# A change to a kernel

A Trainium2 kernel in Tile. Each change is traced through the code before it is run; then its result is given, and at the end why.

## The inputs

From the reference program:

~~~python
D_MODEL = 1024
BATCH = 1
SEQ = 256
DEPTH = 2
GRID_W = 64
CTX_LEN = 256
EPS = 1e-6
ROPE_BASE = 10000.0
SSM_HEADS = 16
SSM_HEAD_DIM = 64
SSM_INNER = SSM_HEADS * SSM_HEAD_DIM
SSM_GROUPS = 2
SSM_STATE = 128
SSM_CONV = 5
SSM_CHUNK = 128
SSM_CONV_DIM = SSM_INNER + 2 * SSM_GROUPS * SSM_STATE
SWA_Q_HEADS = 8
SWA_KV_HEADS = 2
SWA_HEAD_DIM = 128
SWA_WINDOW = 128
SWA_BLOCK = 128
MLA_HEADS = 8
MLA_Q_RANK = 384
MLA_KV_RANK = 256
MLA_NOPE = 128
MLA_ROPE = 64
MLA_QK = MLA_NOPE + MLA_ROPE
MLA_V = 128
MLA_Q_BLOCK = 128
N_BRANCH = 3
FFN_HIDDEN = -(-8 * D_MODEL // (3 * 256)) * 256
IN_WIDTHS = (
    SSM_CONV_DIM,
    2 * SSM_HEADS,
    SWA_KV_HEADS * SWA_HEAD_DIM,
    SWA_KV_HEADS * SWA_HEAD_DIM,
    MLA_KV_RANK,
    MLA_ROPE,
    SSM_INNER,
    SWA_Q_HEADS * SWA_HEAD_DIM,
    MLA_Q_RANK,
    N_BRANCH * D_MODEL,
)
N_KV_SPLITS = 6
KV_COLS = sum(IN_WIDTHS[:N_KV_SPLITS])
IN_COLS = sum(IN_WIDTHS)
kernel_name = 'hybrid_ssd_swa_mla_dit_block'
~~~

The reference program's inputs, by name, type and shape:

~~~text
x: float32 [1, 256, 1024]
c: float32 [1, 1024]
ctx: float32 [1, 256, 1024]
c_ctx: float32 [1024]
w_mod: float32 [2, 1024, 6144]
b_mod: float32 [2, 6144]
norm1_g: float32 [2, 1024]
norm2_g: float32 [2, 1024]
w_in: float32 [2, 1024, 7904]
ssm_conv_w: float32 [2, 5, 1536]
ssm_conv_b: float32 [2, 1536]
ssm_dt_bias: float32 [2, 2, 16]
ssm_a_log: float32 [2, 2, 16]
ssm_d: float32 [2, 16]
ssm_norm_g: float32 [2, 1024]
swa_q_norm_g: float32 [2, 128]
swa_k_norm_g: float32 [2, 128]
swa_sink: float32 [2, 8]
mla_q_lat_g: float32 [2, 384]
mla_kv_lat_g: float32 [2, 256]
w_mla_uq: float32 [2, 384, 1536]
w_mla_ukv: float32 [2, 256, 2048]
mla_q_norm_g: float32 [2, 192]
mla_k_norm_g: float32 [2, 192]
w_p_ssm: float32 [2, 1024, 1024]
w_p_swa: float32 [2, 1024, 1024]
w_p_mla: float32 [2, 1024, 1024]
w_out: float32 [2, 1024, 1024]
w_ffn_in: float32 [2, 1024, 5632]
w_ffn_out: float32 [2, 2816, 1024]
~~~

## The kernel

This version passes the check below. Parts that the changes do not touch are left out, as marked.

~~~python
import math
from contextlib import ExitStack
from itertools import chain
import numpy as np
import concourse.bass as bass
import concourse.tile as tile
from concourse import mybir
F32 = mybir.dt.float32
F32R = mybir.dt.float32r
BF16 = mybir.dt.bfloat16
AF = mybir.ActivationFunctionType
ALU = mybir.AluOpType
AX = mybir.AxisListType
PSUM = bass.MemoryType.PSUM
DRAM = bass.MemoryType.DRAM
P = 128
D = 1024
KT = 8
SEQ = 256
CTX = 256
DEPTH = 2
EPS = 1e-6
HID = 2816
HT = HID // P
NH = 8
NSSM = 16
NEG = -1.0e30
SWA_SCALE = 128 ** -0.5
MLA_SCALE = 192 ** -0.5
WB = 1024
NU = 74
NRAW = 4
NHI = 3
AHEAD = 200
LAG = 1
R = (2, 4, 6)
F_MOD = (1.5, 0.1)
F_SSM = (6.0, 6.0)
F_SWA = (((5, 0), (4, 1.3)), ((5, 0), (4, 1.3)))
F_MLA = (((1.5, 2.6), (1.5, 2.6), (1.5, 2.6), (4.6, 0)), ((1.5, 2.6), (1.5, 2.6), (1.5, 2.6), (4.6, 0)))
def weave(main, *fills):
    acc = [0.0] * len(fills)
    for x in main:
        for i, fill in enumerate(fills):
            acc[i] += x[i] if isinstance(x, tuple) else x or 0
            while acc[i] > 0:
                c = next(fill, 1e9) or 0.3
                acc[i] -= abs(c)
                if c < 0:
                    break
def drain(gen):
    for _ in gen:
        pass
class Kern:
    def __init__(self, tc, nc, d, es):
        self.tc, self.nc, self.d, self.es = tc, nc, d, es
        self.n = 0
        self.c = es.enter_context(tc.tile_pool(name="const", bufs=1))
        self.lp = es.enter_context(tc.tile_pool(name="layer", bufs=1))
        self.sm = es.enter_context(tc.tile_pool(name="small", bufs=3))
        self.w = es.enter_context(tc.tile_pool(name="wts", bufs=2))
        self.u = es.enter_context(tc.tile_pool(name="units", bufs=NU))
        self.pp = es.enter_context(tc.tile_pool(name="psum", bufs=4, space=PSUM))
        self.dr = es.enter_context(tc.tile_pool(name="scr", bufs=1, space=DRAM))
    def nm(self, s):
        self.n += 1
        return f"{s}_{self.n}"
    def U(self, dt=F32, name="u"):
        return self.u.tile([P, 512], dt, tag="u", name=self.nm(name))
    def HL(self, name, n=512):
        if n == 512:
            return self.U(F32R, name + "h"), self.U(F32R, name + "l")
        t = self.U(F32R, name)
        return t[:, 0:256], t[:, 256:512]
    def S(self, shape, tag, dt=F32, bufs=None):
        return self.sm.tile(list(shape), dt, tag=tag, name=self.nm(tag), bufs=bufs)
    def PS(self, tag):
        return self.pp.tile([P, 512], F32, tag=tag, name=self.nm(tag), bufs={"mm": 4, "s": 2, "t": 2}[tag])
    def wraw(self, src, n):
        raw = self.w.tile([P, WB], F32, tag="raw", name=self.nm("raw"), bufs=NRAW)
        self.nc.sync.dma_start(raw[:, :n], src)
        return raw
    def wsplit(self, src, n):
        nc = self.nc
        raw = self.wraw(src, n)
        hi = self.w.tile([P, WB], F32R, tag="hi", name=self.nm("hi"), bufs=NHI)
        lo = self.w.tile([P, WB], F32R, tag="lo", name=self.nm("lo"), bufs=NHI)
        with self.tc.high_priority(AHEAD):
            nc.scalar.activation(hi[:, :n], raw[:, :n], AF.Copy)
            nc.vector.tensor_tensor(lo[:, :n], raw[:, :n], hi[:, :n].bitcast(F32), ALU.subtract)
        return hi, lo
    def mm3(self, out, a, b, start, stop):
        mm = self.nc.tensor.matmul
        mm(out, a[0], b[0], start=start, stop=False)
        mm(out, a[0], b[1], start=False, stop=False)
        mm(out, a[1], b[0], start=False, stop=stop)
    def hilo(self, hi, lo, src, scale=None):
        nc = self.nc
        if scale is None:
            nc.scalar.activation(hi, src, AF.Copy)
            nc.vector.tensor_tensor(lo, src, hi.bitcast(F32), ALU.subtract)
        else:
            nc.scalar.activation(hi, src, AF.Identity, scale=scale)
            nc.vector.scalar_tensor_tensor(lo, src, scale, hi.bitcast(F32), ALU.mult, ALU.subtract)
    def rsqrt(self, out, v):
        self.nc.gpsimd.tensor_tensor(out, v, self.mhalf[:, 0 : v.free_size()], ALU.pow)
    def setup(self):
        nc, d, c = self.nc, self.d, self.c
        def load(name, shape, pool=None, dt=F32, src=None):
            t = (pool or c).tile(list(shape), dt, name="c_" + name)
            nc.scalar.dma_start(t, d[name] if src is None else src)
            return t
        self.cT = load("cT", [P, KT, 2])
        self.crowd = [self.U(name="crow") for _ in range(2)]
        for j in range(2):
            nc.scalar.dma_start(self.crowd[j][0:2, :], d["crow"][:, j * 512 : j * 512 + 512])
        self.ident = load("ident", [P, P])
        self.ones = c.tile([P, P], F32, name="ones")
        nc.gpsimd.memset(self.ones, 1.0)
        self.mhalf = c.tile([P, 32], F32, name="mhalf")
        nc.gpsimd.memset(self.mhalf, -0.5)
        th = self.S([P, KT, 2], "cth")
        self.cs = c.tile([P, KT, 2], F32, name="cs")
        nc.scalar.activation(th, self.cT, AF.Tanh, scale=0.5)
        nc.vector.scalar_tensor_tensor(self.cs, th, 1.0, self.cT, ALU.add, ALU.mult)
        nc.vector.tensor_scalar(self.cs, self.cs, 0.5, None, ALU.mult)
        for t in self.crowd:
            th = self.U(name="cth")
            nc.scalar.activation(th[0:2, :], t[0:2, :], AF.Tanh, scale=0.5)
            nc.vector.scalar_tensor_tensor(t[0:2, :], th[0:2, :], 1.0, t[0:2, :], ALU.add, ALU.mult)
            nc.vector.tensor_scalar(t[0:2, :], t[0:2, :], 0.5, None, ALU.mult)
        self.mod = [c.tile([P, 48, 2], F32, name=f"mod{l}") for l in range(DEPTH)]
        self.gm = [[c.tile([P, KT, 2], F32, name=f"gm{l}{i}") for i in range(2)] for l in range(DEPTH)]
        x = self.load_x()
        self.bmod = load("b_mod", [P, DEPTH, 48])
        self.g1 = load("g1", [P, DEPTH, KT])
        self.g2 = load("g2", [P, DEPTH, KT])
        self.triu = load("triu", [P, P])
        self.tril = load("tril", [P, P])
        self.params(0)
        return x
    def masks(self):
        nc, c = self.nc, self.c
        self.identb = c.tile([P, P], BF16, name="identb")
        nc.vector.tensor_copy(self.identb, self.ident)
        self.maskb = c.tile([P, 2, P], BF16, name="maskb")
        nc.vector.tensor_scalar(self.maskb[:, 0, :], self.tril, -NEG, NEG, ALU.mult, ALU.add)
        nc.vector.tensor_scalar(self.maskb[:, 1, :], self.triu, -NEG, NEG, ALU.mult, ALU.add)
    def mod_pe(self, l, ch):
        nc = self.nc
        ps = [self.PS("mm")[0:2, :] for _ in range(2)]
        for k in range(KT):
            raw = self.wraw(self.d["w_mod"][l, ch, k], 1024)
            for j in range(2):
                nc.tensor.matmul(ps[j], self.cs[:, k, :], raw[:, j * 512 : j * 512 + 512], start=(k == 0), stop=(k == KT - 1))
            if k < KT - 1:
                yield
        tp = self.PS("t")
        for j in range(2):
            row = self.U(name="modr")[0:2, :]
            nc.scalar.activation(row, ps[j], AF.Copy)
            for m in range(4):
                o = 2 * (4 * j + m)
                nc.tensor.transpose(tp[:, o : o + 2], row[:, m * P : (m + 1) * P], self.ident[0:2, 0:2])
        o = self.mod[l][:, ch * 8 : ch * 8 + 8, :]
        nc.vector.tensor_copy(o, tp[:, 0:16].rearrange("p (m s) -> p m s", s=2))
        self.mod_end(l, ch)
        yield
    def mod_rows(self):
        nc = self.nc
        sel = self.c.tile([P, 2, P], F32, name="sel")
        self.crow = []
        for s in range(2):
            nc.vector.tensor_copy(sel[0:2, s, :], self.ident[0:2, s : s + 1].to_broadcast([2, P]))
            for j in range(2):
                ps = self.PS("s")
                nc.tensor.matmul(ps, sel[0:2, s, :], self.crowd[j][0:2, :], start=True, stop=True)
                t = self.U(name="crow")
                nc.scalar.activation(t, ps, AF.Copy)
                self.crow.append(t)
    def mod_dve(self, l, ch):
        nc = self.nc
        for m in range(8):
            raw = [self.U(name="mraw") for _ in range(2)]
            for j in range(2):
                nc.sync.dma_start(raw[j], self.d["w_modT"][l, ch, m][:, j * 512 : j * 512 + 512])
            for s in range(2):
                o = self.mod[l][:, ch * 8 + m, s : s + 1]
                for j in range(2):
                    junk = self.S([P, 512], "junk", dt=BF16, bufs=1)
                    nc.vector.tensor_tensor_reduce(junk, raw[j], self.crow[2 * s + j], 1.0,
                                                   o if j else 0.0, ALU.mult, ALU.add, o)
                if m == 7 and s == 1:
                    self.mod_end(l, ch)
                yield 1.0
    def mod_end(self, l, ch):
        nc = self.nc
        o = self.mod[l][:, ch * 8 : ch * 8 + 8, :]
        b = self.bmod[:, l, ch * 8 : ch * 8 + 8].unsqueeze(2).to_broadcast([P, 8, 2])
        nc.vector.tensor_tensor(o, o, b, ALU.add)
        if ch in (1, 4):
            g = (self.g1 if ch == 1 else self.g2)[:, l, :].unsqueeze(2).to_broadcast([P, KT, 2])
            gm = self.gm[l][0 if ch == 1 else 1]
            nc.vector.tensor_scalar(gm, o, 1.0, None, ALU.add)
            nc.vector.tensor_tensor(gm, gm, g, ALU.mult)
        elif ch in (2, 5):
            nc.vector.tensor_scalar(o, o, 0.5, None, ALU.mult)
    def norm(self, l, which, streams, x, accs, hs, rest=None):
        nc = self.nc
        gm = self.gm[l][which]
        sh = self.mod[l][:, which * 24 : which * 24 + 8, :]
        bcs, late = {}, []
        def stats(s):
            acc = accs[s]
            st = self.PS("t")
            for j in range(2):
                nc.tensor.matmul(st[:, j : j + 1], acc[:, j * P : (j + 1) * P], self.ones[:, 0:1], start=True, stop=True)
            v = self.S([P, 2], "nv")
            nc.vector.tensor_scalar(v, st[:, 0:2], 1.0 / D, EPS, ALU.mult, ALU.add)
            bcs[s] = self.S([P, 2], "nrs")
            self.rsqrt(bcs[s], v)
        def factor(s):
            dg = self.U(name="ndg")[:, 0:256]
            for j in range(2):
                nc.vector.tensor_scalar(dg[:, j * P : (j + 1) * P], self.ident, bcs[s][:, j : j + 1], None, ALU.mult)
            bcs[s] = self.PS("t")
            nc.tensor.matmul(bcs[s][:, 0:256], self.ones, dg, start=True, stop=True)
        def part(k, s):
            if k == len(hs):
                hs.append((self.U(F32R, "hh"), self.U(F32R, "hl")))
            c = slice(s * 256, s * 256 + 256)
            t = self.U(name="nt")[:, 0:256]
            nc.vector.scalar_tensor_tensor(t, x(k, s), gm[:, k, s : s + 1], bcs[s][:, 0:256], ALU.mult, ALU.mult)
            hi, lo = hs[k][0][:, c], hs[k][1][:, c]
            nc.scalar.activation(hi, t, AF.Identity, bias=sh[:, k, s : s + 1])
            late.append((lo, t, sh[:, k, s : s + 1], hi, (k, s)))
        if rest is None:
            for s in streams:
                stats(s)
            for s in streams:
                factor(s)
            todo = [(k, s) for k in range(KT) for s in streams]
        else:
            rest[0]()
            stats(0)
            rest[1]()
            factor(0)
            todo = [(k, s) for s in streams for k in range(KT)]
        for i, ks in enumerate(todo):
            part(*ks)
            if rest and i == R[0]:
                rest[2]()
            if rest and i == R[1]:
                stats(1)
            if rest and i == R[2]:
                factor(1)
            if len(late) > 1:
                yield self.norm_lo(*late.pop(0))
        yield self.norm_lo(*late.pop(0))
    def norm_lo(self, lo, t, sh, hi, ks):
        self.nc.vector.scalar_tensor_tensor(lo, t, sh, hi.bitcast(F32), ALU.add, ALU.subtract)
        return ks
    def sq_acc(self, accs, k, s, ap):
        nc = self.nc
        if k == 0:
            if s == 0:
                self.acc = self.U(name="acc")
            accs[s] = self.acc[:, s * 256 : s * 256 + 256]
            nc.scalar.activation(accs[s], ap, AF.Square)
        else:
            sq = self.U(name="nsq")[:, 0:256]
            nc.scalar.activation(sq, ap, AF.Square)
            nc.vector.tensor_tensor(accs[s], accs[s], sq, ALU.add)
    def lin_a(self, src, act, cols):
        ps = self.PS("mm")
        n = cols.stop - cols.start
        hi, lo = self.wsplit(src, 1024)
        for k in range(KT):
            w = slice(k * P, (k + 1) * P)
            self.mm3(ps[:, :n], (hi[:, w], lo[:, w]), (act[k][0][:, cols], act[k][1][:, cols]), k == 0, k == KT - 1)
        return ps[:, :n]
    def lin_as(self, srcs, act, cols):
        n = cols.stop - cols.start
        ws = [self.wsplit(src, 1024) for src in srcs]
        pss = [self.PS("mm")[:, :n] for _ in srcs]
        for k in range(KT):
            w = slice(k * P, (k + 1) * P)
            for ps, (hi, lo) in zip(pss, ws):
                self.mm3(ps, (hi[:, w], lo[:, w]), (act[k][0][:, cols], act[k][1][:, cols]), k == 0, k == KT - 1)
        return pss
    def lin_an(self, srcs, act, norm):
        ws = [self.wsplit(src, 1024) for src in srcs]
        pss = []
        for k, s in norm:
            if not pss:
                pss = [self.PS("mm") for _ in srcs]
            w, c = slice(k * P, (k + 1) * P), slice(s * 256, s * 256 + 256)
            for ps, (hi, lo) in zip(pss, ws):
                self.mm3(ps[:, c], (hi[:, w], lo[:, w]), (act[k][0][:, c], act[k][1][:, c]), k == 0, k == KT - 1)
        return pss
    def lin_b(self, blocks, act, n, tts, whole=False):
        pss = {tt: self.PS("mm") for tt in tts}
        k0, tot = 0, sum(b[1] for b in blocks)
        for src, nk in blocks:
            hi, lo = self.wsplit(src, nk * n)
            for tt in tts:
                for k in range(nk):
                    a = act[k0 + k]
                    c = slice(tt * P, (tt + 1) * P)
                    w = slice(k * n, (k + 1) * n)
                    self.mm3(pss[tt][:, :n], (a[0][:, c], a[1][:, c]), (hi[:, w], lo[:, w]),
                             k0 + k == 0, k0 + k == tot - 1)
            k0 += nk
            if not whole:
                yield len(tts) * nk * 3 * n / 2400
        return pss
    def lin_bn(self, blocks, act, n, norm):
        ws = [(*self.wsplit(src, nk * n), nk) for src, nk in blocks[:-1]]
        pss = []
        def mm(w, i, k, s):
            for tt in (2 * s, 2 * s + 1):
                c = slice(tt * P, (tt + 1) * P)
                w_ = slice(i * n, (i + 1) * n)
                self.mm3(pss[tt][:, :n], (act[k][0][:, c], act[k][1][:, c]), (w[0][:, w_], w[1][:, w_]), k == 0, k == KT - 1)
        k1 = KT - blocks[-1][1]
        for k, s in norm:
            if not pss:
                pss = [self.PS("mm") for _ in range(4)]
# ... lines 329 to 334 left out
            if k == 3 or k == 7:
                yield 0
        w = self.wsplit(blocks[-1][0], blocks[-1][1] * n)
        for s in (0, 1):
            for k in range(k1, KT):
                mm(w, k - k1, k, s)
        return pss
    def lin_t(self, ws, act, n, tt):
        ps = self.PS("mm")
        k0, tot = 0, sum(w[1] for w in ws)
        c = slice(tt * P, (tt + 1) * P)
        for (hi, lo), nk in ws:
            for k in range(nk):
                w = slice(k * n, (k + 1) * n)
                self.mm3(ps[:, :n], (act[k0][0][:, c], act[k0][1][:, c]), (hi[:, w], lo[:, w]), k0 == 0, k0 == tot - 1)
                k0 += 1
        return ps
    def params(self, l):
        nc, d, lp = self.nc, self.d, self.lp
        def load(name, shape):
            t = lp.tile(list(shape), F32, tag="p_" + name, name=self.nm("p_" + name))
            nc.scalar.dma_start(t, d[name][l])
            return t
# ... lines 358 to 363 left out
        a = lp.tile([P, 32], F32, tag="p_a", name=self.nm("a"))
# ... lines 365 to 367 left out
        ns = lp.tile([P, 8], F32, tag="p_ns", name=self.nm("ns"))
# ... lines 369 to 371 left out
    def tables(self, l):
# ... lines 373 to 380 left out
        for i in range(2):
            g = gr[:, 2 * P + i * 64 : 2 * P + (i + 1) * 64]
            gk = lp.tile([P, 64], F32, tag=f"p_gk{i}", name=self.nm("gk"))
            nc.vector.tensor_copy(gk, g)
            p["gkr"].append(gk)
            for key, src, w, g in (("rs", ropes, P, gr[:, i * P : (i + 1) * P]), ("rm", ropem, 64, g)):
                t = lp.tile([P, 2, 2, w], F32, tag=f"p_{key}{i}", name=self.nm(key))
                nc.vector.tensor_tensor(t[:, 0], src[:, 0], g.unsqueeze(1).to_broadcast([P, 2, w]), ALU.mult)
                v = lambda ap: ap.rearrange("p (a b f) -> p a b f", a=2, b=2)
                for b in range(2):
                    for tt in range(2):
                        nc.vector.tensor_tensor(v(t[:, 1, tt])[:, :, b], v(src[:, 1, tt])[:, :, b],
                                                v(g)[:, :, 1 - b], ALU.mult)
                p[key].append(t)
# ... lines 395 to 409 left out
    def attend(self, heads, n):
        nc = self.nc
        def blocks():
            for qts, sink, vt, scale, ys, split, fill in heads:
                hd = len(ys)
                ys.append(None)
                y = self.HL("y", n) if split else self.U(name="y")
                groups = {}
                for i, (score, kts, col) in enumerate(qts):
                    last = i == len(qts) - 1
                    end = last or qts[i + 1][2] // 2 != col // 2
                    fin = (lambda hd=hd, ys=ys, y=y: ys.__setitem__(hd, y)) if last else None
                    yield score, kts, col, sink, vt, y, groups, end, split, fin, scale, fill
# ... lines 423 to 425 left out
        while True:
            lag.append(cur)
            old, cur, new = lag.pop(0), new, next(it, None)
            if not (old or cur or new or pv or any(lag)):
                return
            if old:
                pt, kts = old[0], old[1][1]
                tp = self.PS("t")
                for i in range(len(kts)):
                    nc.tensor.transpose(tp[:, i * P : (i + 1) * P], pt[:, i * P : (i + 1) * P], self.ident)
            if new:
                score, kts, sink, scale, fill = new[0], new[1], new[3], new[10], new[11]
# ... lines 438 to 449 left out
            if old:
                _, kts, col, _, vt, y, groups, end, split, fin, *_ = old[1]
                g = col // 2
                if g not in groups:
                    groups[g] = [(self.U(F32R, "pth"), self.U(F32R, "ptl")) for _ in range(len(kts) // 2)]
                for j, (ph, pl) in enumerate(groups[g]):
                    o = lambda x: x.rearrange("p (k q) -> p k q", k=2)[:, :, (col % 2) * P : (col % 2) * P + P]
                    self.hilo(o(ph), o(pl), tp[:, j * 256 : j * 256 + 256].rearrange("p (k q) -> p k q", k=2))
                if end:
                    pv.append((groups.pop(g), kts, g, vt, y, split, fin))
# ... lines 460 to 476 left out
    def attend_pv(self, pts, kts, g, vt, y, split, fin):
        O = self.PS("mm")
        for i, k in enumerate(kts):
            c = slice((i % 2) * 256, (i % 2) * 256 + 256)
            self.mm3(O[:, 0:256], vt(k), (pts[i // 2][0][:, c], pts[i // 2][1][:, c]), i == 0, i == len(kts) - 1)
        c = slice(g * 256, g * 256 + 256)
        if split:
            self.hilo(y[0][:, c], y[1][:, c], O[:, 0:256])
        else:
            self.nc.scalar.activation(y[:, c], O[:, 0:256], AF.Copy)
        if fin:
            fin()
    def ssm_inproj(self, l, h, norm):
# ... lines 490 to 499 left out
        blocks = [(d["w_ckd"][l, i], 2) for i in range(4)]
        if norm is None:
            pss = yield from self.lin_b(blocks, h, 352, tts)
        else:
            pss = yield from self.lin_bn(blocks, h, 352, norm)
        for tt in tts:
            ps = pss[tt]
# ... lines 507 to 543 left out
        ps = self.PS("t")
        f3 = lambda ap: ap.rearrange("p (t h) -> p t h", t=4)
        nc.tensor.matmul(f3(ps[:, 0:64]), self.triu, da[:, :, 0, :], start=True, stop=True)
        nc.tensor.matmul(f3(ps[:, 64:128]), self.tril, da[:, :, 1, :], start=True, stop=True)
        nc.tensor.matmul(ps[:, 128:256], self.ones, da.rearrange("p t d h -> p (t d h)"), start=True, stop=True)
        fg = self.fg = d4(0, 2)
        for i in range(2):
# ... lines 551 to 564 left out
        ps = self.PS("t")
        nc.tensor.transpose(ps[:, 0:P], fg.rearrange("p t d h -> p (t d h)"), self.ident)
        nc.vector.tensor_copy(fgT, ps[:, 0:P])
        scr = self.scr = self.dr.tile([P, P], F32, tag="scr", name=self.nm("scr"))
# ... lines 569 to 576 left out
        def first(m):
            n = cols(m).stop
            ps = self.lin_a(self.d["w_xbc"][l, m], h, cols(m))
            x, v = xv[m] = self.U(name="cx"), self.U(name="cv")
            def out():
                nc.scalar.activation(x[:, :n], ps, AF.Copy)
                nc.scalar.activation(v[:, :n], ps, AF.Identity, scale=w[:, m, 2:3], bias=p["convb"][:, m : m + 1])
            return out
        def second(m):
            n = cols(m).stop
            x, v = xv[m]
            r3 = lambda t: t[:, :n].rearrange("p (s t) -> p s t", s=n // 256)
            for j in (0, 1, 3, 4):
                i, o = slice(max(0, j - 2), 256 + min(0, j - 2)), slice(max(0, 2 - j), 256 + min(0, 2 - j))
                nc.vector.scalar_tensor_tensor(r3(v)[:, :, o], r3(x)[:, :, i], w[:, m, j : j + 1], r3(v)[:, :, o], ALU.mult, ALU.add)
            t = th[m] = self.U(name="cth")
            nc.scalar.activation(t[:, :n], v[:, :n], AF.Tanh)
        def third(m):
            n = cols(m).stop
            t, v = th.pop(m), xv[m][1]
            nc.vector.scalar_tensor_tensor(v[:, :n], t[:, :n], 1.0, v[:, :n], ALU.add, ALU.mult)
            if m >= 10:
                self.cTt[m - 10] = v
            elif m >= 8:
                self.bT[m - 8] = v
# ... lines 602 to 633 left out
    def zproj(self, l, h, tts):
        nc = self.nc
        self.z = {}
        for g in range(2):
            pss = yield from self.lin_b([(self.d["w_z"][l, g, i], 2) for i in range(4)], h, 512, tts)
            for tt in tts:
                t = self.U(name="z")
                nc.scalar.activation(t, pss[tt], AF.Tanh, scale=0.5)
                nc.vector.scalar_tensor_tensor(t, t, 1.0, pss[tt], ALU.add, ALU.mult)
                self.z[tt, g] = t
# ... lines 644 to 654 left out
        def state_x(i):
            if i < len(chains):
                g, tt, dr, _, _ = chains[i]
                xd = xds[i] = self.U(name="xd")
                nc.gpsimd.tensor_tensor(v8(xd), v8(self.xs[tt, g]), b64(self.wd[:, tt, dr, hs(g)]), ALU.mult)
# ... lines 660 to 674 left out
        def loads(i):
            if i < len(steps):
                g, tt, q = steps[i]
                eb[i] = [self.U(name="ef"), self.U(name="eb")]
                for dr in range(2):
                    r0 = tt * 32 + dr * 16 + 8 * g + 4 * q
                    nc.sync.dma_start(e3(eb[i][dr]), self.scr[r0 : r0 + 4, :].partition_broadcast(P))
# ... lines 682 to 702 left out
        def second(i):
            g, tt, q = steps[i]
            e, cb = eb[i], tile_[g, tt]
            for j in range(4):
                hh = 8 * g + 4 * q + j
                sl = e[1][:, j * P : (j + 1) * P]
                nc.vector.scalar_tensor_tensor(sl, cb[:, 1], self.dt[:, tt, 1, hh : hh + 1], sl, ALU.mult, ALU.add)
            nc.vector.tensor_tensor(e[0], e[0], e[1], ALU.mult)
# ... lines 711 to 731 left out
        def fourth(i):
            g, tt, q = steps[i]
            if q == 1:
                for u in yos.pop((g, tt)):
                    nc.gpsimd.tensor_tensor(self.xs[tt, g], self.xs[tt, g], u, ALU.add)
        def fifth(i):
            g, tt, q = steps[i]
            if q == 1:
                z = self.z[tt, g]
                nc.vector.tensor_tensor(z, z, self.xs[tt, g], ALU.mult)
                sq = self.U(name="sq")
                nc.scalar.activation(sq, z, AF.Square, accum_out=ss[:, tt, g : g + 1])
# ... lines 744 to 767 left out
    def ssm_out(self, tts):
# ... lines 769 to 782 left out
        for m in range(KT):
# ... lines 784 to 786 left out
            yh, yl = self.HL("yt", n * P)
            self.hilo(yh[:, : n * P], yl[:, : n * P], ps[:, : n * P], scale=p["ssm_ng"][:, m : m + 1])
            ys.append((yh, yl))
            yield
    def swa_kv(self, l, h):
# ... lines 792 to 797 left out
        for tt in range(4):
# ... lines 799 to 801 left out
            for j in range(2):
                nc.scalar.activation(sq[:, 0:P], pss[tt][:, j * P : (j + 1) * P], AF.Square, accum_out=ss[:, tt, j : j + 1])
            self.hilo(vh[tt // 2][:, o], vl[tt // 2][:, o], pss[tt][:, 256:512])
        v = ss.rearrange("p a b -> p (a b)")
        nc.vector.tensor_scalar(v, v, 1.0 / P, EPS, ALU.mult, ALU.add)
# ... lines 807 to 818 left out
        for g in range(2):
            ps = self.PS("t")
            for tt in range(4):
                src = (ro if tt < 2 else kr[1])[:, (tt % 2) * 256 + g * P : (tt % 2) * 256 + g * P + P]
                nc.tensor.transpose(ps[:, tt * P : (tt + 1) * P], src, self.ident)
            kh, kl = self.U(F32R, "kTh"), self.U(F32R, "kTl")
            self.hilo(kh[:, 0:256], kl[:, 0:256], ps[:, 0:256])
            self.hilo(kh[:, 256:512], kl[:, 256:512], ps[:, 256:512], scale=p["gswa"][:, 1:2])
            self.kT.append((kh, kl))
        self.vs = (vh, vl)
    def swa_q(self, l, h, g, tts):
# ... lines 830 to 855 left out
        for i in range(4):
            ps = self.PS("t")
            for tt in tts:
                nc.tensor.transpose(ps[:, tt * P : (tt + 1) * P], qr[tt][:, i * P : (i + 1) * P], self.ident)
            qh, ql = self.HL("qT", n)
            self.hilo(qh[:, 0:256], ql[:, 0:256], ps[:, 0:256])
            if n == 512:
                self.hilo(qh[:, 256:512], ql[:, 256:512], ps[:, 256:512], scale=p["gswa"][:, 0:1])
            qT.append((qh, ql))
            yield 0.2 * len(tts)
        self.qT[g] = qT
    def swa_heads(self, l, g, tts):
# ... lines 868 to 871 left out
        def vt(k):
            o = slice((k % 2) * 256 + g * P, (k % 2) * 256 + g * P + P)
            return vh[k // 2][:, o], vl[k // 2][:, o]
        def score(i, tt):
            c = slice(tt * P, (tt + 1) * P)
            def f(ps, nk):
                k0 = 0 if tt < 2 else 256
                a = (qT[i][0][:, c], qT[i][1][:, c])
                self.mm3(ps[:, :nk], a, (kh[:, k0 : k0 + nk], kl[:, k0 : k0 + nk]), True, tt >= 2)
                if tt < 2:
                    o = slice((1 - tt) * P, (1 - tt) * P + P)
                    nc.tensor.matmul(ps[:, o], self.identb, self.maskb[:, tt, :], start=False, stop=True)
            return f
        for i in range(4):
# ... lines 886 to 888 left out
    def mla_prep(self, l, h, tts):
        nc, p = self.nc, self.p
        self.ckT = []
        for j in range(2):
            ps = self.PS("t")
            for tt in range(4):
                nc.tensor.transpose(ps[:, tt * P : (tt + 1) * P], self.lat[tt][:, j * P : (j + 1) * P], self.ident)
            a, b = self.U(F32R, "ckh"), self.U(F32R, "ckl")
            self.hilo(a, b, ps, scale=p["glat"][:, 3 + j : 4 + j])
            self.ckT.append((a, b))
        kro, tmp = self.U(name="kro"), self.U(name="rt")
# ... lines 900 to 904 left out
        ps = self.PS("t")
        for tt in range(4):
            nc.tensor.transpose(ps[:, tt * P : (tt + 1) * P], kro[:, tt * P : (tt + 1) * P], self.ident)
        kh, kl = self.U(F32R, "krh"), self.U(F32R, "krl")
        self.hilo(kh, kl, ps)
        self.kr = (kh, kl)
        yield 2.6
# ... lines 912 to 927 left out
        for j in range(3):
            ps = self.PS("t")
            for tt in tts:
                nc.tensor.transpose(ps[:, tt * P : (tt + 1) * P], cq[tt][:, j * P : (j + 1) * P], self.ident)
            a, b = self.HL("cq", n * P)
            self.hilo(a[:, : n * P], b[:, : n * P], ps[:, : n * P], scale=p["glat"][:, j : j + 1])
            cqT.append((a, b))
        self.cqT = cqT
        yield 2.0
    def mla_pair(self, l, hp, tts):
        nc, p = self.nc, self.p
        n = len(tts) * P
        ws = [(self.wsplit(self.d["w_ukv"][l, hp], 1024), 2)]
        vh = [self.U(F32R, "vh") for _ in range(2)]
        vl = [self.U(F32R, "vl") for _ in range(2)]
        kr = [self.U(name="kraw") for _ in range(2)]
        ss = self.S([P, 4, 2], "ssk", bufs=1)
        for tt in range(4):
# ... lines 946 to 952 left out
            nc.scalar.activation(o3(kr[tt // 2]), pv[:, :, 0, :], AF.Copy)
            self.hilo(o3(vh[tt // 2]), o3(vl[tt // 2]), pv[:, :, 1, :])
            if tt < 3:
                yield 1.3
# ... lines 957 to 960 left out
        yield -1.3
        ws = [(self.wsplit(self.d["w_uq"][l, hp][:, 0:768], 768), 2), (self.wsplit(self.d["w_uq"][l, hp][:, 768:1152], 384), 1)]
        qr = {}
        ss = self.S([P, 4, 4], "ssq", bufs=1)
# ... lines 965 to 984 left out
        for j in range(2):
            ps = self.PS("t")
            for tt in range(4):
                nc.tensor.transpose(ps[:, tt * P : (tt + 1) * P],
                                    kr[tt // 2][:, (tt % 2) * 256 + j * P : (tt % 2) * 256 + j * P + P], self.ident)
            kh, kl = self.U(F32R, "kTh"), self.U(F32R, "kTl")
            self.hilo(kh, kl, ps, scale=p["gmla"][:, 1:2])
            kT.append((kh, kl))
            yield -0.9
# ... lines 994 to 1008 left out
        for j in range(2):
            ps = self.PS("t")
            for tt in tts:
                nc.tensor.transpose(ps[:, tt * P : (tt + 1) * P], qr[tt][:, j * P : (j + 1) * P], self.ident)
            a, b = self.HL("qT", n)
            self.hilo(a[:, :n], b[:, :n], ps[:, :n], scale=p["gmla"][:, 0:1])
            qT.append((a, b))
            yield 0.2 * nt
        for j in range(2):
            ps = self.PS("t")
            for tt in tts:
                nc.tensor.transpose(ps[:, tt * P : (tt + 1) * P], rot[tt][:, j].rearrange("p c w -> p (c w)"), self.ident)
            a = self.U(F32R, "qR")
            nc.scalar.activation(a[:, :n], ps[:, :n], AF.Copy)
# ... lines 1023 to 1026 left out
    def mla_heads(self, l, hp, tts):
# ... lines 1028 to 1030 left out
        def head(j):
            kh, kl = kT[j]
            def vt(k):
                o = slice((k % 2) * 256 + j * P, (k % 2) * 256 + j * P + P)
                return vh[k // 2][:, o], vl[k // 2][:, o]
            def score(tt):
                c = slice(tt * P, (tt + 1) * P)
                def f(ps, nk):
                    k0 = 0 if tt < 2 else 256
                    ks = slice(k0, k0 + nk)
                    self.mm3(ps[:, :nk], (qT[j][0][:, c], qT[j][1][:, c]), (kh[:, ks], kl[:, ks]), True, False)
                    nc.tensor.matmul(ps[:, :nk], qR[j][:, c], rh[:, ks], start=False, stop=False)
                    nc.tensor.matmul(ps[:, :nk], qR[j][0:64, c], rl[0:64, ks], start=False, stop=True)
                return f
            return [(score(tt), (0, 1, 2, 3) if tt < 2 else (2, 3), tt) for tt in tts], None, vt
        for j in range(2):
            yield head(j)
    def gates(self, l, b, h, cols, out):
        nc = self.nc
        n = cols.stop - cols.start
        for m in range(KT):
            ps = self.lin_a(self.d["w_g"][l, b * 8 + m], h, cols)
            if n == 512:
                t = self.U(name="gate")
                nc.scalar.activation(t, ps, AF.Tanh, scale=0.5)
                o = self.dr.tile([P, 512], F32, tag=f"gate{b}{m}", name=self.nm("gated"))
# ... lines 1057 to 1064 left out
            yield n / 100
    def fetch(self, src, name):
        if src.space != DRAM:
            return src
        t = self.U(name=name)
        self.nc.sync.dma_start(t, src)
        return t
    def branch(self, l, b, ys, gates, merged, cols):
        nc = self.nc
        n = cols.stop - cols.start
        ahead = self.lin_as([self.d["w_p"][l, b, m] for m in range(3)], ys, cols) if b == 2 else ()
        for m in range(KT):
            t = self.fetch(gates[m], "gt")
            mg = self.fetch(merged[m], "mg") if b else None
            ps = ahead[m] if m < len(ahead) else self.lin_a(self.d["w_p"][l, b, m], ys, cols)
            nc.vector.scalar_tensor_tensor(t, t, 1.0, ps, ALU.add, ALU.mult)
            if b:
                nc.gpsimd.tensor_tensor(t, t, mg, ALU.add)
            if b == 2:
                hi, lo = self.HL("mg", n)
                self.hilo(hi, lo, t)
                merged[m] = (hi, lo)
            elif n == 512:
                o = self.dr.tile([P, 512], F32, tag=f"merged{b}{m}", name=self.nm("mergedd"))
                nc.gpsimd.dma_start(o, t)
                merged[m] = o
            else:
                merged[m] = t
            yield n / 100
    def split(self, ys, cols):
        out = []
        for y in ys:
            a, b = self.HL("ys", cols.stop)
            self.hilo(a[:, cols], b[:, cols], y[:, cols])
            out.append((a, b))
        return out
    def residual(self, l, ps, ch, m, src, dst, streams, accs):
        for s in streams:
            self.nc.vector.scalar_tensor_tensor(dst(m, s), ps[:, s * 256 : s * 256 + 256], self.mod[l][:, ch * 8 + m, s : s + 1],
                                                src(m, s), ALU.mult, ALU.add)
            if accs is not None:
                self.sq_acc(accs, m, s, dst(m, s))
    def load_x(self):
        xs = []
        for k in range(KT):
            t = self.U(name="x")
            self.nc.scalar.dma_start(t, self.d["xT"][:, k, :])
            xs.append(t)
        return lambda k, s=None: xs[k] if s is None else xs[k][:, s * 256 : s * 256 + 256]
    def layer(self, l, x, accs, rest):
        nc, d = self.nc, self.d
        last = l == DEPTH - 1
        cols = slice(0, 256) if last else slice(0, 512)
        n = cols.stop
        tts = range(2) if last else range(4)
        streams = (0,) if last else (0, 1)
        h = []
        norm = self.norm(l, 0, (0, 1), x, accs, h, rest)
        if rest is None:
            drain(norm)
            norm = None
        gt, merged = [[], [], []], [None] * KT
        gates = lambda b: self.gates(l, b, h, cols, gt[b])
        branch = lambda b, ys: self.branch(l, b, ys, gt[b], merged, cols)
        if l == 0:
            self.masks()
        post = chain(self.ssm_inproj(l, h, norm), self.tables(l))
        for _ in range(5):
            next(post)
        drain(self.ssm_conv(l, h, last, post))
        drain(post)
        fill = chain(self.zproj(l, h, tts), self.swa_kv(l, h), gates(0))
        weave(self.ssm_core(l, tts, F_SSM[l]), fill)
        drain(fill)
        q = [self.swa_q(l, h, g, tts) for g in range(2)]
        out = self.ssm_out(tts)
        for _ in zip(out, q[0]):
            pass
        drain(out)
        drain(q[0])
        for _ in range(5):
            next(q[1])
        ys = self.yssm
        self.pair, self.cqT = {}, None
        mod = iter(())
        if not last:
            self.mod_rows()
            mod = chain(*[self.mod_dve(0, ch) for ch in (2, 4, 3)])
        ysw, ym = [], []
        def branch1():
            while len(ysw) < NH or ysw[-1] is None:
                yield 0.3
            yield from branch(1, self.split(ysw, cols))
        def pairs():
            while self.cqT is None:
                yield -0.1
            for hp in range(4):
                yield from self.mla_pair(l, hp, tts)
        other = chain(branch(0, ys), q[1], self.mla_prep(l, h, tts), gates(1), gates(2), branch1())
        pairs = pairs()
        def heads():
            for g in range(2):
                while g not in self.qT:
                    next(other, None)
                for x in self.swa_heads(l, g, tts):
                    yield *x, SWA_SCALE, ysw, False, (*F_SWA[l][g], F_MOD[0])
            for hp in range(4):
                while self.cqT is None:
                    next(other, None)
                while hp not in self.pair:
                    next(pairs, None)
                for x in self.mla_heads(l, hp, tts):
                    yield *x, MLA_SCALE, ym, True, (*F_MLA[l][hp], F_MOD[1])
        weave(self.attend(heads(), n), other, pairs, mod)
        drain(other)
        drain(mod)
        drain(branch(2, ym))
        mg = merged
        if l == 0:
            x = self.load_x()
        accs = {}
        ahead = self.lin_as([d["w_o"][l, m] for m in range(3)], mg, cols)
        for m in range(KT if last else KT - 2):
            ps = ahead[m] if m < 3 else self.lin_a(d["w_o"][l, m], mg, cols)
            self.residual(l, ps, 2, m, x, x, streams, accs)
            if m == 4 and not last:
                self.mod_rows()
        rest = None
        if not last:
            ms = (KT - 2, KT - 1)
            ws = [self.wsplit(d["w_o"][l, m], 1024) for m in ms]
            pss = [self.PS("mm") for _ in ms]
            def mm(i, s):
                c = slice(s * 256, s * 256 + 256)
                for k in range(KT):
                    w = slice(k * P, (k + 1) * P)
                    self.mm3(pss[i][:, c], [v[:, w] for v in ws[i]], (mg[k][0][:, c], mg[k][1][:, c]), k == 0, k == KT - 1)
            xa, acca = x, accs
            res = lambda i, s: self.residual(l, pss[i], 2, ms[i], xa, xa, (s,), acca)
            for i in range(2):
# ... lines 1205 to 1208 left out
        if not last:
            mod = chain(self.mod_dve(0, 5), *[self.mod_dve(1, ch) for ch in range(6)])
        h = []
        norm = self.norm(l, 1, streams, x, accs, h, rest)
        acts = []
        if last:
            drain(norm)
            ahead = self.lin_as([d["w_fi"][l, j] for j in range(3)], h, cols)
        else:
            ahead = self.lin_an([d["w_fi"][l, j] for j in range(3)], h, norm)
        lin = lambda j: ahead[j] if j < 3 else self.lin_a(d["w_fi"][l, j], h, cols)
        for i in range(HT):
            ps = lin(2 * i)
# ... lines 1222 to 1226 left out
            a, b = self.HL("act", n)
            self.hilo(a[:, :n], b[:, :n], t[:, :n])
            acts.append((a, b))
            for _ in range(4):
                next(mod, None)
        if not last:
            self.params(l + 1)
        xo, accs = x, None
        if l == 0:
            xl = [[self.U(name="xl") for _ in range(4)] for _ in range(2)]
            xo = lambda k, s: xl[s][k // 2][:, (k % 2) * 256 : (k % 2) * 256 + 256]
            accs = {}
        def ws(m):
            for k0, nk in ((0, 8), (8, 8), (16, 6)):
                hi, lo = self.wsplit(d["w_fo"][l, m][:, k0 * P : (k0 + nk) * P], nk * P)
                for k in range(nk):
                    yield hi[:, k * P : (k + 1) * P], lo[:, k * P : (k + 1) * P]
        def mm(ps, w, k, c):
            self.mm3(ps[:, c], w, (acts[k][0][:, c], acts[k][1][:, c]), k == 0, k == HT - 1)
        for m in range(KT if last else KT - 1):
            ps = self.PS("mm")
            for k, w in enumerate(ws(m)):
                mm(ps, w, k, cols)
            self.residual(l, ps, 5, m, x, xo, streams, accs)
            for _ in range(4):
                next(mod, None)
        if last:
            return xo, accs, None
        drain(mod)
        ps, ws = self.PS("mm"), list(ws(KT - 1))
        c = slice(0, 256), slice(256, 512)
        for k, w in enumerate(ws):
            mm(ps, w, k, c[0])
        res = lambda s: self.residual(l, ps, 5, KT - 1, x, xo, (s,), accs)
        res(0)
        part = lambda a, b: lambda: [mm(ps, ws[k], k, c[1]) for k in range(a, b)]
        return xo, accs, (part(0, 10), part(10, HT), lambda: res(1))
    def run(self):
        x = self.setup()
        accs = {}
        for k in range(KT):
            t = self.U(name="nsq")
            if k == 0:
                self.acc = t
            self.nc.scalar.activation(t, x(k), AF.Square)
            if k:
                self.nc.vector.tensor_tensor(self.acc, self.acc, t, ALU.add)
        accs = [self.acc[:, s * 256 : s * 256 + 256] for s in range(2)]
        drain(self.mod_pe(0, 1))
        drain(self.mod_pe(0, 0))
        rest = None
        for l in range(DEPTH):
            x, accs, rest = self.layer(l, x, accs, rest)
        for k in range(KT):
            self.nc.sync.dma_start(self.d["out"][:, k, :], x(k, 0))
def trace(tc, nc, d):
    with ExitStack() as es:
        Kern(tc, nc, d, es).run()
def pack(i):
    f = np.float32
    L = DEPTH
    ca = np.ascontiguousarray
    o = {}
    def part(v, *lead):
        return ca(np.moveaxis(v.reshape(*lead, -1, P), -1, -2))
    def wa(w):
        n, k, m = w.shape
        return ca(w.reshape(n, k // P, P, m // P, P).transpose(0, 3, 2, 1, 4)).reshape(n, m // P, P, -1)
    def wb(w, nk):
        n, k, m = w.shape
        return ca(w.reshape(n, k // (P * nk), nk, P, m).transpose(0, 1, 3, 2, 4)).reshape(n, k // (P * nk), P, nk * m)
    xc = np.concatenate([i["x"][0], i["ctx"][0]], axis=0)
    o["xT"] = ca(xc.T.reshape(KT, P, 512).transpose(1, 0, 2))
    o["cT"] = ca(np.stack([i["c"][0], i["c_ctx"]], axis=-1).reshape(KT, P, 2).transpose(1, 0, 2))
    o["w_mod"] = ca(i["w_mod"][0:1, :, 0 : 2 * D].reshape(1, KT, P, 2, D).transpose(0, 3, 1, 2, 4))
    o["w_modT"] = ca(i["w_mod"].transpose(0, 2, 1)).reshape(L, 6, 8, P, D)
    o["crow"] = ca(np.stack([i["c"][0], i["c_ctx"]]))
    o["b_mod"] = ca(part(i["b_mod"], L).transpose(1, 0, 2))
    o["g1"] = ca(part(i["norm1_g"], L).transpose(1, 0, 2))
    o["g2"] = ca(part(i["norm2_g"], L).transpose(1, 0, 2))
    w = i["w_in"]
    cuts = np.cumsum([0, 1536, 32, 256, 256, 256, 64, 1024, 1024, 384, 3072])
    xbc, dt, k, v, ckv, kr, z, q, cq, gt = [w[:, :, cuts[j] : cuts[j + 1]] for j in range(10)]
    o["w_xbc"] = wa(xbc)
    o["w_ckd"] = wb(np.concatenate([ckv, kr, dt], axis=-1), 2)
    o["w_kv"] = wb(np.concatenate([k, v], axis=-1), 2)
# ... lines 1313 to 1336 left out
    def rope(w):
        n = w // 4
        inv = (np.float32(10000.0) ** (-np.arange(n, dtype=f) / np.float32(n))).astype(f)
        t = np.arange(SEQ)
        ang = np.stack([(t // 64).astype(f)[:, None] * inv, (t % 64).astype(f)[:, None] * inv], axis=1)
        c, s = np.cos(ang).astype(f), np.sin(ang).astype(f)
        return np.stack([c, c], axis=2).reshape(SEQ, w), np.stack([-s, s], axis=2).reshape(SEQ, w)
# ... lines 1344 to 1351 left out
def kernel(**inputs):
    import concourse.bacc as _bacc
    from concourse.bass_utils import run_bass_kernel_spmd as _run
    arrays = pack({k: np.asarray(v) for k, v in inputs.items()})
    nc = _bacc.Bacc("TRN2", target_bir_lowering=False, num_devices=1)
    d = {k: nc.dram_tensor("in_" + k, a.shape, mybir.dt.from_np(a.dtype), kind="ExternalInput").ap() for k, a in arrays.items()}
    d["out"] = nc.dram_tensor("out_0", (P, KT, 256), F32, kind="ExternalOutput").ap()
    with tile.TileContext(nc) as tc:
        trace(tc, nc, d)
    r = _run(nc, [{"in_" + k: a for k, a in arrays.items()}], core_ids=[0])
    got = r.results[0]["out_0"]
    return np.ascontiguousarray(got.transpose(2, 1, 0).reshape(1, SEQ, D))
~~~

## The check

Each version is built for the chip and then run in the instruction-level simulator with its race detector on. The run must end, and the outputs must be finite and agree with the reference within bounds. A version can fail by a data race, a semaphore race, a deadlock, NaN or inf, wrong values, a read of memory that it has not written, or a refusal by the build. The simulator fills memory that was never written with NaN and refuses most reads of bytes that still belong to an earlier tile. Tile gives a tile its slot at its first write; tiles of one tag take their slots in the order in which the code first writes them, while other ready work may be reordered; a deadlock over slots is found when the kernel is built.

## Change 1, to the kernel above

~~~diff
--- before.py
+++ after.py
@@ -80,12 +80,12 @@
         raw = self.w.tile([P, WB], F32, tag="raw", name=self.nm("raw"), bufs=NRAW)
         self.nc.sync.dma_start(raw[:, :n], src)
         return raw
-    def wsplit(self, src, n):
+    def wsplit(self, src, n, ahead=AHEAD):
         nc = self.nc
         raw = self.wraw(src, n)
         hi = self.w.tile([P, WB], F32R, tag="hi", name=self.nm("hi"), bufs=NHI)
         lo = self.w.tile([P, WB], F32R, tag="lo", name=self.nm("lo"), bufs=NHI)
-        with self.tc.high_priority(AHEAD):
+        with self.tc.high_priority(ahead):
             nc.scalar.activation(hi[:, :n], raw[:, :n], AF.Copy)
             nc.vector.tensor_tensor(lo[:, :n], raw[:, :n], hi[:, :n].bitcast(F32), ALU.subtract)
         return hi, lo
@@ -124,6 +124,9 @@
         nc.scalar.activation(th, self.cT, AF.Tanh, scale=0.5)
         nc.vector.scalar_tensor_tensor(self.cs, th, 1.0, self.cT, ALU.add, ALU.mult)
         nc.vector.tensor_scalar(self.cs, self.cs, 0.5, None, ALU.mult)
+        t = self.U(F32R, "csr")
+        self.csr = [t[:, i * 16 : i * 16 + 16].rearrange("p (k s) -> p k s", s=2) for i in range(2)]
+        self.hilo(*self.csr, self.cs)
         for t in self.crowd:
             th = self.U(name="cth")
             nc.scalar.activation(th[0:2, :], t[0:2, :], AF.Tanh, scale=0.5)
@@ -150,12 +153,13 @@
         nc = self.nc
         ps = [self.PS("mm")[0:2, :] for _ in range(2)]
         for k in range(KT):
-            raw = self.wraw(self.d["w_mod"][l, ch, k], 1024)
+            hi, lo = self.wsplit(self.d["w_mod"][l, ch, k], 1024, 10)
             for j in range(2):
-                nc.tensor.matmul(ps[j], self.cs[:, k, :], raw[:, j * 512 : j * 512 + 512], start=(k == 0), stop=(k == KT - 1))
+                w = slice(j * 512, j * 512 + 512)
+                self.mm3(ps[j], [v[:, k, :] for v in self.csr], (hi[:, w], lo[:, w]), k == 0, k == KT - 1)
             if k < KT - 1:
                 yield
-        tp = self.PS("t")
+        tp = self.PS("s")
         for j in range(2):
             row = self.U(name="modr")[0:2, :]
             nc.scalar.activation(row, ps[j], AF.Copy)
@@ -239,6 +243,8 @@
                 stats(s)
             for s in streams:
                 factor(s)
+            if l == 0:
+                yield
             todo = [(k, s) for k in range(KT) for s in streams]
         else:
             rest[0]()
@@ -1121,6 +1127,8 @@
         h = []
         norm = self.norm(l, 0, (0, 1), x, accs, h, rest)
         if rest is None:
+            next(norm)
+            drain(self.mod_pe(0, 0))
             drain(norm)
             norm = None
         gt, merged = [[], [], []], [None] * KT
@@ -1263,8 +1271,7 @@
         return xo, accs, (part(0, 10), part(10, HT), lambda: res(1))
     def run(self):
         x = self.setup()
-        accs = {}
-        for k in range(KT):
+        for k, _ in enumerate(self.mod_pe(0, 1)):
             t = self.U(name="nsq")
             if k == 0:
                 self.acc = t
@@ -1272,8 +1279,6 @@
             if k:
                 self.nc.vector.tensor_tensor(self.acc, self.acc, t, ALU.add)
         accs = [self.acc[:, s * 256 : s * 256 + 256] for s in range(2)]
-        drain(self.mod_pe(0, 1))
-        drain(self.mod_pe(0, 0))
         rest = None
         for l in range(DEPTH):
             x, accs, rest = self.layer(l, x, accs, rest)
~~~

### Trace

1. Hunks in the diff's order.
 - `wsplit` gains `ahead=AHEAD`, used only in `high_priority(ahead)`; tags raw, hi and lo keep 4, 3 and 3 slots.
 - `setup` adds one F32R unit tile "csr" (tag u) with two [128,8,2] views over columns 0:16 and 16:32, filled by `hilo` from `self.cs`.
 - `mod_pe` replaces two fp32 matmuls per k with two `mm3` calls on split operands (mm banks, partitions 0:2); `tp` moves from PSUM tag t to s.
 - `norm` gets a bare `yield` after both factors when `rest is None` and `l == 0`.
 - `layer` calls `next(norm)`, drains `mod_pe(0, 0)`, then drains the norm.
 - `run` walks `mod_pe(0, 1)` as the loop that squares x, and drops `accs = {}` and both drains.

2. `wsplit`. Every other caller passes two arguments and keeps 200; `mod_pe` passes 10. Can a later split with 200 overtake a split of `mod_pe(0, 0)` and hold the slots it needs? First writes within one tag follow code order, so hi number 17 (the first of `lin_b`) cannot take a slot before hi number 16. The same order holds for raw and lo, so the three tags advance together: hi k+3 waits on the matmuls of hi k, and those need only csr, hi k, lo k and an mm bank, all obtained earlier. No cycle forms. `raw` is read in full by both split instructions, with n = 1024 = WB.

3. csr. Is the view legal and written before it is read? `t[:, i * 16 : i * 16 + 16].rearrange("p (k s) -> p k s", s=2)` gives k = 8, s = 2, matching `self.cs` at [P, KT, 2]. i=0 covers bytes 0:64 and i=1 bytes 64:128, which are disjoint. `nc.scalar.activation(hi, src, AF.Copy)` writes the first; `nc.vector.tensor_tensor(lo, src, hi.bitcast(F32), ALU.subtract)` writes the second. Both come after `nc.vector.tensor_scalar(self.cs, self.cs, 0.5, None, ALU.mult)`, and Tile adds the waits. The same `hilo` already runs on 3-D bitcast views in `attend`, on the same engines. All inputs start at partition 0, so the Vector instruction has no two inputs in different quadrants. The new Scalar and Vector instructions sit among the tanh instructions of setup, with tracked operands.

4. csr's lifetime. It lasts until the matmuls of `mod_pe(0, 0)` in layer 0. Does tag u run out? Until then it holds 8 x tiles, 2 crowd tiles, csr, the accumulator, and briefly cth, nsq, modr and ndg tiles. That is about 25 of 74. The hh/hl pairs (16) are first written after `mod_pe(0, 0)`, still well below 74.

5. The matmuls. Operands: `v[:, k, :]` is [128,2] F32R with unit step at byte offset 8k; the moving operand is `hi[:, w]`, [128,512] F32R; the output is [2,512] fp32, exactly one 2 KiB bank. Both operands were produced as F32R by ScalarE or VectorE writes. Trip k=0: j=0 starts bank A with start=True, then two accumulations; j=1 does the same in bank B. Trip k=3: no start. Trip k=7: the last product carries stop. Does one group's start clear the other's bits? The Trainium skill's PSUM page says a first matmul clears only the bank containing its output, on the quadrants it writes; A and B are separate banks, so the sums survive. It also mentions that float32r forces col_grp, yet the clear still follows written quadrants. M=2 lies in quadrant 0 alone, and only partitions 0:2 are read back.

 The values: hi·hi + hi·lo + lo·hi leaves out lo·lo, the same split that all other TensorE projections here use. `d["w_mod"]` is [1,2,8,128,1024], so `[0, ch, k]` is [128,1024] for ch 0 and 1. Whether the builder objects to an F32R stationary operand of two columns is not stated by the Trainium skill; the count is even and the columns are contiguous, and the TensorE page ties its load only to column count. This stays as residual risk.

6. The move of `tp`. Why does tag t matter? After `next(norm)`, `bcs[0]` and `bcs[1]` each hold a t bank (2 of 2) until the `part` calls, which come after `drain(self.mod_pe(0, 0))`. With `tp` on t, its first write would wait for parts that wait for `sh`. On s the bank is free: s has two, no `mod_rows` or attention has run yet, and `mod_pe(0, 1)`'s s bank is released after its copy. Transposes write tp columns 0..15 and `tp[:, 0:16]` reads exactly those, so nothing unwritten is read.

7. mm banks. `mod_pe(0, 1)` takes 2 of 4, `mod_pe(0, 0)` the other 2 or released ones, and the stats and factor matmuls use only t. ScalarE's copies of `ps[j]` precede release. That closes the tag.

8. `run`'s loop. How many trips does `enumerate(self.mod_pe(0, 1))` give? The inner yield fires for k = 0..6, seven times, and the final `yield` after `mod_end` makes eight. So k runs 0..7: trip 0 sets `self.acc`, trip 3 adds x(3), trip 7 adds x(7) after `mod_end(0, 1)` has written gm[0][0]. On the ninth request the generator ends with nothing left to do. All eight squares enter `accs`.

9. The `norm` split. `next(norm)` runs `stats` and `factor` for s=0 and 1: they read accs, ones, mhalf and ident, all written. `sh` is only sliced there. `mod_pe(0, 0)` then writes mod[0][:, 0:8, :] and adds the bias; `self.bmod` was loaded in setup. The parts, traced afterwards, read `sh` as activation bias, so Tile sees the write first. gm came from step 8. The remaining yields go to `drain`, which ignores values.

10. Where else could the bare `yield` surface? `for k, s in norm` in `lin_an` would fail on None. At l=0 which=1 the call passes a `rest` whose assignment lies in the left-out lines 1205 to 1208; the `if not last` block around them builds `mm` and `res` for it, and `norm` indexes rest[0..2]. Layer 1's first norm gets the three-part tuple returned by layer 0, and its second has l=1, so neither reaches the yield. Nothing printed sends None to an unpacking loop.

11. Removed lines: `accs = {}` was overwritten later anyway, and both drains reappear, one as the loop and one in `layer` ahead of its only consumer. `self.cs` keeps its readers through csr.

12. Weighing: no fault was found. The riskiest new access is the parts' read of `sh` and the two held t banks across `mod_pe(0, 0)`; `tp = self.PS("s")` together with the drain before `drain(norm)` closes it. The remaining doubt is a builder rule on the narrow F32R stationary operand. The forecast is that the version passes.

Verdict before the run: it passes the check (chance of passing: 90 in 100).

### Result

The version passed the check.

## Why change 1 passed

A near version deadlocked:

~~~text
DeadlockException: Deadlock detected!
Tile sel_8375 (needed by I-8376, InstTensorCopy from kernel.py::178) is waiting for a slot of tag 'sel' (without tag= or offset=, a tile's tag is its name) of pool 'const' (bufs=1); all of that tag's slots are held by sel_3177.
Tile p_convw_2517_10812 (needed by I-10813, InstDMACopy from kernel.py::362) is waiting for a slot of tag 'p_convw' of pool 'layer' (bufs=1); all of that tag's slots are held by p_convw_15_135.
Tile p_convb_2518_10814 (needed by I-10815, InstDMACopy from kernel.py::362) is waiting for a slot of tag 'p_convb' of pool 'layer' (bufs=1); all of that tag's slots are held by p_convb_16_137.
[cut]
~~~

From that version to this one:

~~~diff
--- before.py
+++ after.py
@@ -160,5 +160,5 @@
             if k < KT - 1:
                 yield
-        tp = self.PS("t")
+        tp = self.PS("s")
         for j in range(2):
             row = self.U(name="modr")[0:2, :]
~~~

The place closest to breaking is the pair of `t` banks held across `mod_pe(0, 0)`. When `next(norm)` returns, `factor` has put both `bcs` tiles in tag `t`, which has two slots. Their last readers, the `scalar_tensor_tensor` calls in `part`, come after the drain of `mod_pe(0, 0)`. The line that keeps this right is `tp = self.PS("s")`.

In the near version `tp` was `self.PS("t")`, so its transposes waited for a `bcs` slot. That read of `bcs` does not itself need `sh`. However, the first `hi` write does, through `bias=sh[:, k, s : s + 1]`, and `sh` comes from `tp`. Tag `u` is first written in code order, so the second `nt` cannot pass that blocked `hh`. The remaining `bcs` reads stall, both banks stay held and the cycle closes. The slot-order rule is the stated Tile rule; the bank count is in the code.

The printed part of the message, which is cut, does not name `tp`. It lists `sel` and `p_convw` waits, likely downstream of the stalled norm. The cause is pinned by the single differing line. In the kernel before the change both `mod_pe` drains preceded `norm`, so `tp` on `t` met no held bank.

The trace in hindsight. The forecast was right. Step 6 decided it: two `t` banks held by `bcs`, with `tp` on `s`. Step 6 is incomplete: "its first write would wait for parts that wait for `sh`" omits that the vector read of `bcs` needs no `sh`; the first-write order of tag `u` (`nt`, `hh`, `nt`) is what ties them. The recounted numbers agree: eight trips of `mod_pe(0, 1)`, 16 splits before `lin_b`. Step 10 rested on the left-out assignment of `rest`; the pass settles that no None reaches `for k, s in norm`. Step 5's doubt about a two-column F32R stationary operand is settled for build and simulator; on a chip it is not run.

To carry over. When a generator is paused while it holds every PSUM slot of a tag, check that the code run during the pause takes no slot of that tag, and follow first-write order in the shared unit tag to see whether the holders can be released.
